# A change to a kernel

A Trainium2 kernel in raw Bass. Each change is traced through the code before it is run; then its result is given, and at the end why.

## The inputs

From the reference program:

~~~python
D_MODEL = 1024
BATCH = 1
SEQ = 1024
DEPTH = 1
DEC_BATCH = 8
DEC_SEQ = 8
PAST_LEN = 256
PAGE_SIZE = 128
HEAD_DIM = 64
N_HEADS = D_MODEL // HEAD_DIM
H_A = (3 * N_HEADS) // 8
G_B = N_HEADS // 4
H_C = N_HEADS - H_A - G_B
W_A = H_A * HEAD_DIM
W_B = G_B * HEAD_DIM
W_C = H_C * HEAD_DIM
MIX_WIDTH = W_A + W_B + W_C
GDN_CONV = 4
GDN_CHUNK = 64
CHUNK = 128
FOX_QBLOCK = 128
D_FF = 2816
FFN_CONV = 3
N_IN = 4 * W_A + 2 * H_A + 2 * W_B + 3 * W_C + H_C
EPS = 1e-6
NEG_INF = -1e30
kernel_name = 'hymba_gdn_gmlp_fox_convffn_step'
~~~

The reference program's inputs, by name, type and shape:

~~~text
x_prompt: float32 [1, 1024, 1024]
x_sample: float32 [8, 8, 1024]
state_gdn_conv: float32 [1, 8, 3, 1152]
state_gdn_S: float32 [1, 8, 6, 64, 64]
cache_fox_k: float32 [1, 20, 128, 6, 64]
cache_fox_v: float32 [1, 20, 128, 6, 64]
cache_fox_logf: float32 [1, 20, 128, 6]
state_ffn_conv: float32 [1, 8, 2, 5632]
page_table: int32 [8, 2]
c_prompt: float32 [1, 1024]
c_sample: float32 [8, 1024]
w_ada: float32 [1, 1024, 6144]
b_ada: float32 [1, 6144]
g_pre_mix: float32 [1, 1024]
g_post_mix: float32 [1, 1024]
g_pre_ffn: float32 [1, 1024]
g_post_ffn: float32 [1, 1024]
w_in: float32 [1, 1024, 3218]
w_out: float32 [1, 1024, 1024]
gdn_conv_w: float32 [1, 4, 1152]
gdn_A_log: float32 [1, 6]
gdn_dt_bias: float32 [1, 6]
gdn_norm_g: float32 [1, 64]
chunk_ln_g: float32 [1, 256]
chunk_ln_b: float32 [1, 256]
chunk_w_s: float32 [1, 4, 128, 128]
chunk_b_s: float32 [1, 4, 128]
fox_f_bias: float32 [1, 6]
w_up: float32 [1, 1024, 5632]
ffn_conv_w: float32 [1, 3, 5632]
w_down: float32 [1, 2816, 1024]
~~~

## The kernel

This version passes the check below. Parts that the changes do not touch are left out, as marked.

~~~python
from contextlib import ExitStack
import concourse.bass as bass
import numpy as np
from concourse import mybir
F32 = mybir.dt.float32
BF16 = mybir.dt.bfloat16
F32R = mybir.dt.float32r
I32 = mybir.dt.int32
ACT = mybir.ActivationFunctionType
ALU = mybir.AluOpType
AX = mybir.AxisListType
P = 128
# ... lines 13 to 15 left out
NT = SEQ // P
NBATCH = 8
# ... lines 18 to 21 left out
H_A, G_B, H_C = 6, 4, 6
W_A, W_B, W_C = H_A * HD, G_B * HD, H_C * HD
PAIRS = H_A // 2
# ... lines 25 to 49 left out
C_CAUS = C_ROW48 + H_C * SSEQ
# ... lines 51 to 61 left out
def constants():
# ... lines 63 to 73 left out
    for h in range(H_C):
# ... lines 75 to 109 left out
    same = i // SSEQ == j // SSEQ
# ... lines 111 to 119 left out
class Chain:
    def __init__(self, eng, sem, base=0):
        self.eng, self.sem, self.base, self.n = eng, sem, base, 0
    def link(self, ins, K=None):
        self.n += 1
        ins.then_inc(self.sem, 1)
        if K:
            wait_apart(self.eng, K, (self.sem, self.base + self.n))
        else:
            self.eng.wait_ge(self.sem, self.base + self.n)
# ... lines 130 to 132 left out
    for sem, n in waits:
        eng.wait_ge(sem, n)
def after(eng, sem, n):
    if not (isinstance(n, int) and n <= 0):
        eng.wait_ge(sem, n)
# ... lines 138 to 143 left out
    def sem(name, ahead=0):
        taken.append(nc.alloc_semaphore(name=name))
        if ahead:
            nc.sync.sem_inc(taken[-1], ahead)
        return taken[-1]
# ... lines 149 to 171 left out
def token_projection(nc, ctx, K):
    with ExitStack() as own:
        sem = stage_semaphores(nc, own)
        sb = lambda n, s, d=F32: own.enter_context(nc.sbuf_tensor(n, s, d))
# ... lines 176 to 202 left out
        st = sb("tp_st", [P, 6])
# ... lines 204 to 333 left out
            def split(r):
                s, i = r // 4, r % 4
                n = TM_PARTS[s][1]
                pool.wait_ge(whi_set, r + 1)
                pool.tensor_tensor(weights(s)[:, 1, 2 * i:2 * i + 2], raw[:, r % 2, :, 0:n], weights(s)[:, 0, 2 * i:2 * i + 2],
                                   ALU.subtract).then_inc(wlo_p, 1)
# ... lines 340 to 356 left out
        def _(pe):
            def turn(t):
# ... lines 359 to 361 left out
                for kk in range(KD):
                    last = pe.transpose(psX[:, kk, 0:n], xt[0:n, t % 2, kk * P:(kk + 1) * P], K.ident[0:n, 0:n])
# ... lines 364 to 448 left out
            def split(r):
                s, i = r // 4, r % 4
                n = TM_PARTS[s][1]
                act.wait_ge(raw_in[r % 2], 16 * (r // 2 + 1))
                if s == 2:
                    act.wait_ge(z_mm, NTT)
                act.activation(weights(s)[:, 0, 2 * i:2 * i + 2], raw[:, r % 2, :, 0:n], ACT.Copy).then_inc(whi_set, 1)
# ... lines 456 to 491 left out
        def _(dve):
# ... lines 493 to 502 left out
            def split(r):
                s, i = r // 4, r % 4
                n = TM_PARTS[s][1]
                dve.wait_ge(whi_set, r + 1)
                dve.tensor_tensor(weights(s)[:, 1, 2 * i:2 * i + 2], raw[:, r % 2, :, 0:n], weights(s)[:, 0, 2 * i:2 * i + 2],
                                  ALU.subtract).then_inc(wlo_d, 1)
# ... lines 509 to 516 left out
            def h(t):
# ... lines 518 to 522 left out
                else:
                    chain = Chain(dve, h_chain)
                    for n, (o, a, b, op) in enumerate(made):
                        ins = dve.tensor_tensor(o, a, b, op)
                        if n == len(made) // 2 - 1:
                            chain.link(ins)
                    ins.then_inc(h_set, 1)
            def moments(t):
                n = ROWS[t]
                dve.wait_ge(z_out, t + 1)
                ln.link(dve.bn_stats(st[0:n], uv[0:n, t % 2, W_B:2 * W_B]))
                dve.bn_aggr(mv[0:n, 0:2], st[0:n]).then_inc(ln_var, 1)
            def layernorm(t):
# ... lines 536 to 540 left out
                ln.link(dve.tensor_scalar(v, v, mv[0:n, 0:1], mv[0:n, 3:4], ALU.subtract, ALU.mult))
                ln.link(dve.tensor_tensor(v, v, lng[0:n], ALU.mult))
                dve.tensor_tensor(v, v, lnb[0:n], ALU.add).then_inc(vln_set, 1)
            def gated(t):
# ... lines 545 to 549 left out
                oc.link(dve.tensor_tensor(o.rearrange("p (g d) -> p g d", g=G_B),
# ... lines 551 to 578 left out
def feature_projection(nc, ctx, K):
    with ExitStack() as own:
        sem = stage_semaphores(nc, own)
        sb = lambda n, s, d=F32: own.enter_context(nc.sbuf_tensor(n, s, d))
# ... lines 583 to 621 left out
        def _(sp):
# ... lines 623 to 629 left out
            for i in range(FT):
# ... lines 631 to 633 left out
                if i == 1:
                    sp.wait_ge(row_dve, 10)
                    sp.dma_start(K.rows[R_LNB:R_LNB + H_A], logf[0:H_A]).then_inc(row_in, 16)
                    sp.dma_start(K.logf_out, logf[64:64 + H_C]).then_inc(k_out, 16)
                    sp.dma_start(K.scr_nd, K.rows[64:64 + H_C, 0:SEQ]).then_inc(k_out, 16)
# ... lines 639 to 718 left out
            def split(i):
                pool.wait_ge(w_hi_set, i + 1)
                after(pool, fm_mm, i - 1)
                pool.tensor_tensor(w_lo[:, i % 2], wf[:, i % 2], w_hi[:, i % 2], ALU.subtract).then_inc(w_lo_set, 1)
# ... lines 723 to 735 left out
        def _(act):
            act.wait_ge(zero_set, 3)
            def split(i):
                act.wait_ge(w_in[i % 2], 16 * (i // 2 + 1))
                after(act, fm_mm, i - 1)
                act.activation(w_hi[:, i % 2], wf[:, i % 2], ACT.Copy).then_inc(w_hi_set, 1)
# ... lines 742 to 764 left out
            chain = Chain(act, row_act)
# ... lines 766 to 772 left out
            chain.link(act.activation(x[:, SEQ:TOK], sample, ACT.Identity, bias=bias[:, 0:1]))
            act.sem_inc(fm_out, 1)
            chain.link(act.activation(e, x, ACT.Abs))
            chain.link(act.activation(e, e, ACT.Exp, scale=-1.0))
            act.activation(nexpA[32:64], bias[32:64, 1:2], ACT.Exp)
            chain.link(act.activation(e, e, ACT.Ln, bias=1.0))
# ... lines 779 to 789 left out
                    act.wait_ge(r_out, 16 * NQK)
                    act.activation(ln[:], ln[:], ACT.Ln).then_inc(ln_set, 1)
                act.wait_ge(fm_mm, i + 1)
                scale = HD ** -0.5 if c < PAIRS else 1.0
                for o, z in thirds(K.qkc[:, c], ps[i % 2]):
                    act.activation(o, z, ACT.Copy, scale=scale)
                act.activation(K.qkc[:, c, SEQ:TOK], ps[i % 2][:, 2, REST:REST + NSAMP], ACT.Copy, scale=scale).then_inc(fm_out, 1)
                if i + 2 < FT:
                    split(i + 2)
            act.wait_ge(row_tm, NT + 1)
            act.activation(K.ec[:], K.tm[:, :, 2 * H_A:5 * H_A], ACT.Exp)
            act.wait_ge(row_mm, NT + 2)
            act.activation(K.gl[:], psR[:, 0:PAIRS * 16].rearrange("p (j n) -> p j n", j=PAIRS), ACT.Exp).then_inc(fin, 1)
        @block.vector
        def _(dve):
            dve.wait_ge(small_in, 80)
            def conv(i):
                k = i % 2
                chain = Chain(dve, conv_chain, i * 6)
                yp = yb[:, i % 3, 0:SEQ]
                ys = yb[:, i % 3, SEQ:TOK].rearrange("p (b s) -> p b s", s=SSEQ)
                dve.wait_ge(fm_out, i + 2)
                dve.wait_ge(halo_set, i + 1)
                after(dve, q_out[i % 3], 16 * (i // 3))
                for tap in range(TAPS_A):
                    w = cw[:, i, tap:tap + 1]
                    a, b = zp[:, k, tap:tap + SEQ], zs[:, k, :, tap:tap + SSEQ]
                    if tap == 0:
                        one = dve.tensor_scalar(yp, a, w, None, ALU.mult)
                        two = dve.tensor_scalar(ys, b, w, None, ALU.mult)
                    else:
                        one = dve.scalar_tensor_tensor(yp, a, w, yp, ALU.mult, ALU.add)
                        two = dve.scalar_tensor_tensor(ys, b, w, ys, ALU.mult, ALU.add)
                    if tap < TAPS_A - 1:
                        one.then_inc(conv_chain, 1)
                        chain.n += 1
                        chain.link(two)
                two.then_inc(conv_set, 1)
            def norm(a):
                after(dve, r_out, 16 * a)
                for p, (c, w) in enumerate(PIECES):
                    dve.wait_ge(n_mm, 3 * a + p + 1)
                    dve.tensor_scalar(rb[:, c:c + w], N_BANK[p][0:2, 0:w], EPS, float(HD) if a < PAIRS else 1.0, ALU.add, ALU.mult)\
                        .then_inc(r_set, 1)
            chain = Chain(dve, row_dve)
            x, e = rowx[:], rowe[:]
            r = slice(32, 32 + H_A)
            f = slice(64, 64 + H_C)
            dve.wait_ge(row_act, 4)
            dve.memset(K.rows[96:128, :], 0.0)
            chain.link(dve.scalar_tensor_tensor(K.rows[32:64, :], x[32:64], 0.0, e[32:64], ALU.max, ALU.add))
            chain.link(dve.scalar_tensor_tensor(logf[64:96], x[64:96], 0.0, e[64:96], ALU.min, ALU.subtract))
            chain.link(dve.scalar_tensor_tensor(logf[0:32], x[0:32], 0.0, e[0:32], ALU.min, ALU.subtract))
            chain.link(dve.tensor_scalar(K.rows[32:64, :], K.rows[32:64, :], nexpA[32:64], -1.0, ALU.mult, ALU.mult))
            chain.link(dve.tensor_scalar(K.rows[64:96, :], logf[64:96], -1.0, None, ALU.mult))
            chain.link(dve.tensor_copy(x[32:32 + H_A], K.rows[r, :]))
            chain.link(dve.tensor_copy(x[64:64 + H_C], K.rows[f, :]))
            chain.link(dve.tensor_tensor_scan(K.rows[r, :], reset[r], x[r], 0.0, ALU.mult, ALU.add))
            chain.link(dve.tensor_tensor_scan(K.rows[f, :], reset[f], x[f], 0.0, ALU.mult, ALU.add))
            g = K.rows[r, 0:SEQ].rearrange("p (t n) -> p t n", n=P)
            dve.tensor_tensor(K.rows[96:96 + H_A, 0:SEQ].rearrange("p (t n) -> p t n", n=P),
                              g[:, :, P - 1:P].broadcast_to([H_A, NT, P]), g, ALU.subtract)
            g = K.rows[r, SEQ:TOK].rearrange("p (t n) -> p t n", n=SSEQ)
            chain.link(dve.tensor_tensor(K.rows[96:96 + H_A, SEQ:TOK].rearrange("p (t n) -> p t n", n=SSEQ),
                                         g[:, :, SSEQ - 1:SSEQ].broadcast_to([H_A, NBATCH, SSEQ]), g, ALU.subtract))
            for i in range(FT_A):
                conv(i)
                if 0 < i <= NQK:
                    norm(i - 1)
            for t in range(NT + 1):
                n = P if t < NT else NSAMP
                dve.wait_ge(row_mm, t + 1)
                dve.tensor_copy(K.tm[0:n, t], (psR, psN)[t % 2][0:n, 0:5 * H_A]).then_inc(row_tm, 1)
def forgetting_attention(nc, ctx, K):
    with ExitStack() as own:
        sem = stage_semaphores(nc, own)
        sb = lambda n, s, d=F32: own.enter_context(nc.sbuf_tensor(n, s, d))
        UNITS = PAIRS * NT
        QC = 2 * P
        nb = sb("fa_nb", [P, 2, 2, SEQ])
# ... lines 870 to 882 stand in the diff
        table = sb("ca_table", [1, NBATCH * NPAGE], I32)
        kp = sb("ca_k", [P, 2, PAIRS, PAST])
        vp = sb("ca_v", [P, 2, NPAGE, W_C])
        vo = sb("ca_vo", [SSEQ, 2, W_C])
        dn = sb("ca_dn", [R, 2, KEYS])
        qb = sb("ca_q", [P, 2, PAIRS, R])
        pc = sb("ca_p", [R, KEYS])
        ptc = sb("ca_pt", [P, NPAGE + 1, R])
        stc = sb("ca_st", [R, 4])
        dgc = sb("ca_dg", [R, R])
        own48 = sb("ca_own48", [R, NBATCH, SSEQ])
        (table_in, ca_clear, ca_q, own_mm, own_set, ca_dn, ca_s, ca_max, ca_p, ca_dg, ca_t, ca_pt, ca_v, ca_hi, ca_lo) = (
            sem("ca_" + n) for n in "table_in clear q own_mm own_set dn s max p dg t pt v hi lo".split())
        page_in = [sem("ca_page_in0"), sem("ca_page_in1")]
        LOADS = 16 * (3 * NPAGE + 1)
        FIRST = 2
        OUT = 512 - PAIRS * NSAMP
        rows_of = [slice(0, HD), slice(HD, P)]
        free = [(psO[1], rows_of[0]), (psO[0], rows_of[1])]
        groups = []
        for u in range(UNITS):
            for hh in range(2):
                for b in range(0, u % NT + 1, 4):
                    groups.append((u, hh, b, min(4, u % NT + 1 - b)))
        group_of = {g[:3]: n for n, g in enumerate(groups)}
        on_dve = [n % 2 == 1 for n in range(len(groups))]
        done_act = [sum(not d for d in on_dve[:n + 1]) for n in range(len(groups))]
        done_dve = [sum(on_dve[:n + 1]) for n in range(len(groups))]
        block = own.enter_context(nc.Block())
        def transposed(eng, n):
            if on_dve[n]:
                eng.wait_ge(pt_dve, done_dve[n])
            else:
                eng.wait_ge(pt_act, done_act[n])
        def spread(eng, n):
            u, hh, b, size = groups[n]
            q, i = u // 2, u % NT
            eng.wait_ge(t_mm, n + 1)
            if q >= 2:
                eng.wait_ge(pv_mm, 2 * (q - 2) + hh + 1)
            dst, src = pt[:, hh, q % 2, b:b + size, (i % 2) * P:(i % 2 + 1) * P], psT[n % 2][:, 0:size, :]
            if on_dve[n]:
                eng.tensor_copy(dst, src).then_inc(pt_dve, 1)
            else:
                eng.activation(dst, src, ACT.Copy).then_inc(pt_act, 1)
        def output(eng, q, hh):
            j, m = q // (NT // 2), q % (NT // 2)
            at = rows_of[hh], 5 + j, slice(m * QC, (m + 1) * QC)
            src = psO[hh][rows_of[hh], 0:QC]
            if eng is nc.scalar:
                eng.wait_ge(pv_mm, 2 * q + hh + 1)
                eng.activation(K.h_hi[at], src, ACT.Copy).then_inc(o_act, 1)
            else:
                eng.wait_ge(o_act, 2 * q + hh + 1)
                eng.tensor_tensor(K.h_lo[at], src, K.h_hi[at], ALU.subtract).then_inc(o_dve, 1)
        def mine(u, dve):
            return [n for n, g in enumerate(groups) if g[0] == u and on_dve[n] == dve]
        @block.sync
        def _(sp):
            def decays(j):
                for hh in range(2):
                    after(sp, max_set, 2 * NT * (j - 1))
                    sp.dma_start(nb[:, j % 2, hh], K.scr_nd[2 * j + hh:2 * j + hh + 1].broadcast_to([P, SEQ])).then_inc(nb_in[j % 2], 16)
            def pages(b):
                k, t = b % 2, SEQ + b * SSEQ
                after(sp, ca_v, b - 1)
                for pg in range(NPAGE):
                    v = sp.value_load(table[0:1, b * NPAGE + pg:b * NPAGE + pg + 1], min_val=0, max_val=NPOOL - 1)
                    rows = slice(pg * PAGE, (pg + 1) * PAGE)
                    sp.dma_start(kp[:, k, :, rows], K.ckT[bass.ds(v, 1)].rearrange("a p j n -> (a p) j n")).then_inc(page_in[k], 16)
                    sp.dma_start(vp[:, k, pg, :], K.cv[bass.ds(v, 1)].rearrange("a p n -> (a p) n")).then_inc(page_in[k], 16)
                    src = K.clf[bass.ds(v, 1)].rearrange("a p n -> (a p) n").unsqueeze(1).broadcast_to([H_C, SSEQ, PAGE])
                    sp.dma_start(dn[:, k, rows], src).then_inc(page_in[k], 16)
                sp.dma_start(vo[:, k], K.scr_v[t:t + SSEQ]).then_inc(page_in[k], 16)
            sp.dma_start(table[:], K.page_table).then_inc(table_in, 16)
            decays(0)
            sp.wait_ge(table_in, 16)
            pages(0)
            decays(1)
            for b in range(1, NBATCH):
                pages(b)
                if b == 3:
                    decays(2)
        @block.gpsimd
# ... lines 967 to 978 stand in the diff
                j, i = u // NT, u % NT
                n = (i + 1) * P
                after(pe, max_set, 2 * u)
                for c in range(0, n, 512):
                    w = min(512, n - c)
                    for hh in range(2):
                        r = rows_of[hh]
                        pe.matmul(psS[hh][:, c:c + w], K.qkc[r, j, i * P:(i + 1) * P], K.qkc[r, PAIRS + j, c:c + w],
                                  start=True, stop=(c + w < n))
                for hh in range(2):
# ... lines 989 to 1002 stand in the diff
                for hh in range(2):
                    for u in (2 * q, 2 * q + 1):
                        for b in range(0, u % NT + 1, 4):
                            transposed(pe, group_of[u, hh, b])
                after(pe, o_dve, 2 * q)
                for b in range(2 * m + 2):
                    c = P if b == 2 * m + 1 else 0
                    for hh in range(2):
                        last = pe.matmul(psO[hh][rows_of[hh], c:QC], K.vx[:, b, (2 * j + hh) * HD:(2 * j + hh + 1) * HD], pt[:, hh, q % 2, b, c:QC],
                                         start=(b == 0), stop=(b == 2 * m + 1))
                        if b == 2 * m + 1:
                            last.then_inc(pv_mm, 1)
            def scores_c(b):
                pe.wait_ge(page_in[b % 2], LOADS * (b // 2 + 1))
                pe.wait_ge(ca_q, H_C * (b + 1))
                if b == 0:
                    pe.wait_ge(own_set, 1)
                ps = psO[1][0:R]
                for w, c in ((PAST, 0), (SSEQ, PAST)):
                    for j in range(PAIRS):
                        k = kp[:, b % 2, j, :] if c == 0 else K.qkc[:, PAIRS + j, SEQ + b * SSEQ:SEQ + (b + 1) * SSEQ]
                        last = pe.matmul(ps[:, c:c + w], qb[:, b % 2, j, :], k, start=(j == 0), stop=(j == PAIRS - 1))
                last.then_inc(ca_s, 1)
            def turn_c(b):
                pe.wait_ge(ca_dg, b + 1)
                for c in range(2 * NPAGE):
                    ps, rows = free[c % 2]
                    pe.matmul(ps[rows, c // 2 * R:(c // 2 + 1) * R], pc[:, c * HD:(c + 1) * HD], dgc[:], start=True, stop=True)
                pe.matmul(psO[1][0:SSEQ, NPAGE * R:(NPAGE + 1) * R], pc[:, PAST:KEYS], dgc[:], start=True, stop=True).then_inc(ca_t, 1)
            def values_c(b):
                pe.wait_ge(ca_pt, 3 * (b + 1))
                for j in range(PAIRS):
                    for c in range(NPAGE + 1):
                        for e in range(2):
                            h = 2 * j + e
                            ps, rows = free[e]
                            n = P if c < NPAGE else SSEQ
                            v = (vp[:, b % 2, c] if c < NPAGE else vo[:, b % 2])[:, h * HD:(h + 1) * HD]
                            o = OUT + j * NSAMP + b * SSEQ
                            last = pe.matmul(ps[rows, o:o + SSEQ], v, ptc[0:n, c, h * SSEQ:(h + 1) * SSEQ],
                                             start=(c == 0), stop=(c == NPAGE))
                last.then_inc(ca_v, 1)
            pe.wait_ge(c16_set, 1)
            pe.matmul(psO[1][0:R, 0:NSAMP], K.cst[64:64 + H_C, C_ROW48:C_ROW48 + R], K.rows[64:64 + H_C, SEQ:TOK], start=True, stop=True)\
                .then_inc(own_mm, 1)
            for u in range(UNITS + 2):
                if u < UNITS:
                    scores(u)
                if 1 <= u <= UNITS:
                    turn(u - 1)
                if u >= 3 and u % 2 == 1:
                    values((u - 3) // 2)
                b, step = divmod(u - FIRST, 3)
                if 0 <= b < NBATCH:
                    (scores_c, turn_c, values_c)[step](b)
        @block.scalar
        def _(act):
            def exp(u, hh):
                n = (u % NT + 1) * P
                act.wait_ge(max_set, 2 * u + hh + 1)
                p = pb[:, u % 2, hh, 0:n]
                act.activation(p, p, ACT.Exp, bias=st[:, u % 2, hh, 1:2], accum_out=st[:, u % 2, hh, 2:3]).then_inc(p_set, 1)
            def exp_c(b):
                act.wait_ge(ca_max, b + 1)
                act.activation(pc[:], pc[:], ACT.Exp, bias=stc[:, 1:2], accum_out=stc[:, 2:3]).then_inc(ca_p, 1)
            def spread_c(b):
                act.wait_ge(ca_t, b + 1)
                after(act, ca_v, b)
                for ps, rows in free:
                    act.activation(ptc[rows, 0:NPAGE], ps[rows, 0:NPAGE * R].rearrange("p (c r) -> p c r", c=NPAGE), ACT.Copy)\
                        .then_inc(ca_pt, 1)
                act.activation(ptc[0:SSEQ, NPAGE], psO[1][0:SSEQ, NPAGE * R:(NPAGE + 1) * R], ACT.Copy).then_inc(ca_pt, 1)
            for u in range(UNITS + 2):
                before = mine(u - 1, False) if 0 < u <= UNITS else []
                half = len(before) // 2
                for hh in range(2):
                    if u < UNITS:
                        exp(u, hh)
                    for n in (before[:half], before[half:])[hh]:
                        spread(act, n)
                if (u - FIRST) % 3 == 2 and 0 <= (u - FIRST) // 3 < NBATCH:
                    spread_c((u - FIRST) // 3)
                if u >= 3 and u % 2 == 1:
                    output(act, (u - 3) // 2, 0)
                    output(act, (u - 3) // 2, 1)
                b, step = divmod(u - FIRST, 3)
                if step == 0 and 0 <= b < NBATCH:
                    exp_c(b)
            act.wait_ge(ca_v, NBATCH)
            for ps, rows in free:
                act.activation(K.h_hi[rows, 5:8, SEQ:TOK], ps[rows, OUT:512].rearrange("p (j t) -> p j t", j=PAIRS), ACT.Copy)\
                    .then_inc(ca_hi, 1)
        @block.vector
        def _(dve):
            dve.tensor_copy(c16[:], K.cst[:, C_ID:C_ID + 2 * P]).then_inc(c16_set, 1)
            chain = Chain(dve, at_chain)
            def maximum(u, hh):
                j, i = u // NT, u % NT
                n = (i + 1) * P
                if i == 0:
                    dve.wait_ge(nb_in[j % 2], 32 * (j // 2 + 1))
                dve.wait_ge(s_mm, 2 * u + hh + 1)
                if u >= 2:
                    dve.wait_ge(t_mm, group_of[u - 2, hh, i_last(u - 2)] + 1)
                chain.link(dve.tensor_tensor_reduce(pb[:, u % 2, hh, 0:n], psS[hh][:, 0:n], nb[:, j % 2, hh, 0:n], 1.0, -3e38,
                                                    ALU.add, ALU.max, st[:, u % 2, hh, 0:1]))
                dve.tensor_scalar(st[:, u % 2, hh, 1:2], st[:, u % 2, hh, 0:1], -1.0, None, ALU.mult).then_inc(max_set, 1)
            def i_last(u):
# ... lines 1111 to 1118 stand in the diff
                dve.tensor_scalar(dn[:, b % 2, PAST:KEYS], own48[:, b], dn[:, b % 2, PAST - 1:PAST], None, ALU.add).then_inc(ca_dn, 1)
            def maximum_c(b):
                dve.wait_ge(ca_dn, b + 1)
                dve.wait_ge(ca_s, b + 1)
                after(dve, ca_t, b)
                chain.link(dve.tensor_tensor_reduce(pc[:], psO[1][0:R, 0:KEYS], dn[:, b % 2], 1.0, -3e38, ALU.add, ALU.max, stc[:, 0:1]))
                dve.tensor_scalar(stc[:, 1:2], stc[:, 0:1], -1.0, None, ALU.mult).then_inc(ca_max, 1)
            def scale_c(b):
                dve.wait_ge(ca_p, b + 1)
                chain.link(dve.reciprocal(stc[:, 3:4], stc[:, 2:3]))
                dve.tensor_scalar(dgc[:], K.ident[0:R, 0:R], stc[:, 3:4], None, ALU.mult).then_inc(ca_dg, 1)
            caus = K.cst[0:R, C_CAUS:C_CAUS + SSEQ].unsqueeze(1).broadcast_to([R, NBATCH, SSEQ])
            dve.wait_ge(own_mm, 1)
            chain.link(dve.tensor_tensor(own48[:], psO[1][0:R, 0:NSAMP].rearrange("p (b s) -> p b s", s=SSEQ), caus, ALU.add))
            dve.sem_inc(own_set, 1)
            one = K.cst[0:R, C_TRI + P - 1:C_TRI + P].broadcast_to([R, PAST])
            for u in range(UNITS + 2):
                b, step = divmod(u - FIRST, 3)
                if u < UNITS:
                    maximum(u, 0)
                    maximum(u, 1)
                if step == 1 and 0 <= b < NBATCH:
                    scale_c(b)
                if 1 <= u <= UNITS:
                    for n in mine(u - 1, True):
                        spread(dve, n)
                if u < UNITS:
                    scale(u, 0)
                    scale(u, 1)
                if u >= 3 and u % 2 == 1:
                    output(dve, (u - 3) // 2, 0)
                    output(dve, (u - 3) // 2, 1)
                if step == 0 and 0 <= b < NBATCH:
                    if b == 0:
                        decay_c(0)
                    maximum_c(b)
                if step == 2 and 0 <= b < NBATCH - 1:
                    decay_c(b + 1)
            for e, (ps, rows) in enumerate(free):
                dve.wait_ge(ca_hi, e + 1)
                dve.tensor_tensor(K.h_lo[rows, 5:8, SEQ:TOK], ps[rows, OUT:512].rearrange("p (j t) -> p j t", j=PAIRS),
                                  K.h_hi[rows, 5:8, SEQ:TOK], ALU.subtract).then_inc(ca_lo, 1)
def delta_rule(nc, ctx, K):
    with ExitStack() as own:
        sem = stage_semaphores(nc, own)
        sb = lambda n, s, d=F32: own.enter_context(nc.sbuf_tensor(n, s, d))
        H, G3, NP, NG = H_A, 3, NT + 1, (NT + 2) // 2
        SEQ_OF = [NT] + list(range(NT))
        SIZE = [NSAMP] + [P] * NT
        START = [t * P for t in SEQ_OF]
        GROUP = [[0]] + [[2 * g - 1, 2 * g] for g in range(1, NG)]
        BANK = ((0, 0, 2), (1, 0, 2), (0, 1, 1), (1, 1, 1))
        dc = sb("dr_cst", [P, D_END])
        id16 = sb("dr_id16", [P, P], BF16)
        mk16 = sb("dr_mk16", [P, 4, P], BF16)
        mk8 = sb("dr_mk8", [NSAMP, 4, NSAMP], BF16)
        stg = sb("dr_stg", [P, 3, FT_A, P])
        la = sb("dr_la", [P, 3, H, 2, P])
        ko = sb("dr_ko", [P, NP, H, HD])
        bv = sb("dr_bv", [P, NP, H, HD])
        bm = sb("dr_bm", [96, 2, 16, 16])
        bt = sb("dr_bt", [96, NG, 16, 16])
        btT = sb("dr_btT", [96, 2, 16, 16])
        bx = sb("dr_bx", [96, 256])
        td = sb("dr_td", [P, NP, 2, H, 16])
        T = sb("dr_T", [P, 2, H, P])
        TT = sb("dr_TT", [P, 2, H, P])
        X = sb("dr_X", [P, H, P])
        ot = sb("dr_ot", [P, 2, H, P])
        R = sb("dr_R", [P, H, HD])
        oq = sb("dr_oq", [P, H, HD])
        vn = sb("dr_vn", [P, H, HD])
        osb, oo, sq = (stg[:, k, 2 * PAIRS:FT_A, :].rearrange("p w (a d) -> p (w a) d", a=2) for k in range(3))
        tok = sb("dr_tok", [P, 2, W_A + W_B])
        ss = sb("dr_ss", [P, 3, H])
        mhalf = sb("dr_mhalf", [P, H])
        S = sb("dr_S", [P, PAIRS, HD])
        S2 = sb("dr_S2", [P, PAIRS, HD])
        S0 = sb("dr_S0", [P, PAIRS, NBATCH, HD])
        pick = dc[0:NSAMP, D_SEL:D_SEL + 2 * NBATCH * HD].rearrange("p (w b d) -> p w b d", w=2, b=NBATCH)
# ... lines 1199 to 1206 left out
        (ex_set, ex0_set, x_mm, x_set, y_mm, t_set, tt_set, tt6_set, kq_mm, r_set, r_chain, oq_set, vn_mm, vn_set, s_mm, o_mm,
         s2_set, s_set, osb_set, sq_set, red_set, rn_chain, rn_set, oo_set, og_set, ot_mm, h_set, hh_set) = (
            sem("dr_" + n) for n in ("ex_set ex0_set x_mm x_set y_mm t_set tt_set tt6_set kq_mm r_set r_chain oq_set vn_mm vn_set s_mm "
# ... lines 1210 to 1223 left out
        def substitute(eng, g):
            nb = H * blocks(GROUP[g][0]) * len(GROUP[g])
            k = g % 2
            chain = Chain(eng, sub_chain, 30 * g)
# ... lines 1228 to 1230 left out
            for r in range(15):
# ... lines 1232 to 1234 left out
                chain.link(eng.tensor_tensor(x, m[:, r, r + 1:16].unsqueeze(2).broadcast_to([nb, left, done]),
                                             w[:, r, 0:done].unsqueeze(1).broadcast_to([nb, left, done]), ALU.mult))
                chain.link(eng.tensor_tensor(rest, rest, x, ALU.subtract))
# ... lines 1238 to 1396 left out
        def _(pe):
            def turn_kv(i):
                n = SIZE[i]
                pe.wait_ge(g_in[i % 3], 16 * (i // 3 + 1))
                for w, ps in ((1, bank_k), (2, bank_v)):
                    after(pe, kv_out, 2 * (i - 1) + w)
                    for j in range(PAIRS):
                        last = pe.transpose(ps[0:n, j * P:(j + 1) * P], stg[:, i % 3, w * PAIRS + j, 0:n], K.ident)
# ... lines 1405 to 1509 left out
            def outputs(i):
# ... lines 1511 to 1513 left out
                if i:
# ... lines 1515 to 1520 left out
                    last.then_inc(s_mm, 1)
# ... lines 1522 to 1525 left out
            def turn_out(i):
# ... lines 1527 to 1530 left out
                for j in range(PAIRS):
                    pe.transpose(C[0][:, j * n:(j + 1) * n], flat(oo[0:n])[:, j * P:(j + 1) * P], K.ident[0:n, 0:n])
                for j in range(2):
                    last = pe.transpose(C[1][:, j * n:(j + 1) * n], tok[0:n, i % 2, W_A + j * P:W_A + (j + 1) * P], K.ident[0:n, 0:n])
# ... lines 1535 to 1547 left out
            def sample_turn():
                pe.wait_ge(sk_set, 1)
                for w in range(2):
                    for j in range(PAIRS):
                        last = pe.transpose(C[1 + w][0:NSAMP, j * P:(j + 1) * P], kqT[:, j, 1 - w, :], K.ident)
# ... lines 1553 to 1601 left out
        def _(act):
            act.wait_ge(dc_in, 16)
            act.activation(id16[:], K.ident, ACT.Copy)
# ... lines 1605 to 1682 left out
        def _(dve):
# ... lines 1684 to 1709 left out
            def residual(i):
# ... lines 1711 to 1720 left out
                rc.link(last)
# ... lines 1722 to 1747 left out
            def state(i):
                dve.wait_ge(s_mm, i)
# ... lines 1750 to 1791 left out
def output_projection(nc, ctx, K):
    with ExitStack() as own:
        sem = stage_semaphores(nc, own)
        sb = lambda n, s, d=F32: own.enter_context(nc.sbuf_tensor(n, s, d))
# ... lines 1796 to 1856 left out
        def _(pe):
# ... lines 1858 to 1868 left out
            def turn(t):
# ... lines 1870 to 1872 left out
                for kk in range(KD):
                    last = pe.transpose(psX[:, kk, 0:n], xn[0:n, t % 2, kk * P:(kk + 1) * P], K.ident[0:n, 0:n])
# ... lines 1875 to 1906 left out
        def _(dve):
# ... lines 1908 to 1924 left out
            def h2(t):
# ... lines 1926 to 1930 left out
                else:
                    chain = Chain(dve, h2_chain)
                    for n, (o, a, b, op) in enumerate(made):
                        ins = dve.tensor_tensor(o, a, b, op)
                        if n == len(made) // 2 - 1:
                            chain.link(ins)
# ... lines 1937 to 1942 left out
def ffn_up(nc, ctx, K, yT):
    with ExitStack() as own:
        sem = stage_semaphores(nc, own)
        sb = lambda n, s, d=F32: own.enter_context(nc.sbuf_tensor(n, s, d))
# ... lines 1947 to 1959 left out
        w_hi_set, w_lo_set, small_in, mm, out, halo, chain_s, gelu_set, y_set, zero_set, st_out = (sem("fu_" + n) for n in (
            "w_hi_set w_lo_set small_in mm out halo chain gelu_set y_set zero_set st_out").split())
# ... lines 1962 to 2005 left out
            def split(i, k):
                pool.wait_ge(w_hi_set, i + 1)
                after(pool, mm, i - 1)
                pool.tensor_tensor(w_lo[:, k], wu[:, k], w_hi[:, k], ALU.subtract).then_inc(w_lo_set, 1)
# ... lines 2010 to 2031 left out
            def split(i, k):
                act.wait_ge(w_in[k], 8 * (i - k) + 16)
                after(act, mm, i - 1)
                act.activation(w_hi[:, k], wu[:, k], ACT.Copy).then_inc(w_hi_set, 1)
# ... lines 2036 to 2059 left out
        def _(dve):
            dve.wait_ge(small_in, 32)
            def conv(j, k):
                i = 2 * j + k
                chain = Chain(dve, chain_s, i * 4)
# ... lines 2065 to 2069 left out
                for tap in range(TAPS_F):
# ... lines 2071 to 2078 left out
                    if tap < TAPS_F - 1:
                        one.then_inc(chain_s, 1)
                        chain.n += 1
                        chain.link(two)
# ... lines 2083 to 2095 left out
        sem = stage_semaphores(nc, own)
        sb = lambda n, s, d=F32: own.enter_context(nc.sbuf_tensor(n, s, d))
# ... lines 2098 to 2249 left out
def build(nc, A, O):
    K = Kernel()
    with ExitStack() as ctx:
        sb = lambda stack, n, s, d=F32, side="left": stack.enter_context(nc.sbuf_tensor(n, s, d, side=side))
        sem = lambda n: ctx.enter_context(nc.semaphore(n))
        K.x, K.cT, K.w_ada, K.b_ada, K.cst_d, K.gpre_d = A["x"], A["cT"], A["w_ada"], A["b_ada"], A["cst"], A["gpre"]
        K.dcst_d = A["dcst"]
        K.w_tm_d, K.gn_d, K.lng_d, K.lnb_d, K.wsT_d, K.wsT8_d, K.bs_d = (A[n] for n in "w_tm gn lng lnb wsT wsT8 bs".split())
        K.w_fm_d, K.gprev_d, K.gconv_d, K.bias_d, K.reset_d = (A[n] for n in "w_fm gprev gconv bias reset".split())
        K.page_table, K.ckT, K.cv, K.clf, K.s0_d = (A[n] for n in "page_table ckT cv clf s0".split())
        K.w_out_d, K.gpost_d, K.w_up_d, K.fprev_d, K.fconv_d, K.w_down_d = (
            A[n] for n in "w_out gpost w_up fprev fconv w_down".split())
        K.y, K.v_out, K.chunk_v, K.p_gconv, K.s_gconv, K.k_out, K.logf_out, K.p_S, K.s_S, K.p_fconv, K.s_fconv = (
            O[n] for n in "y v chunk_v p_gconv s_gconv k logf p_S s_S p_fconv s_fconv".split())
        K.scr = nc.dram_tensor("scr_mod", (NSEQ, 6 * D), F32).ap()
        K.scr_x = nc.dram_tensor("scr_x1", (TOK, D), F32).ap()
        K.scr_tok = nc.dram_tensor("scr_tok", (TOK, W_A + W_B), F32).ap()
        K.scr_qkv = nc.dram_tensor("scr_qkv", (P, FT_A, TOK), F32).ap()
        scr_la = nc.dram_tensor("scr_la", (NT + 1, 2, H_A * (P * P + P)), F32).ap()
        K.la_at = lambda i, n, a: head_squares(scr_la[i, a], n)
        K.la_blocks = lambda i, n: diagonal_blocks(scr_la[i, 1], n)
        K.scr_T = nc.dram_tensor("scr_T", (2, NT + 1, 8 * H_A, 256), F32).ap()
        K.scr_v = nc.dram_tensor("scr_v", (TOK, W_C), F32).ap()
        K.scr_nd = nc.dram_tensor("scr_nd", (H_C, SEQ), F32).ap()
        K.cst_in = sem("cst_in")
        with ExitStack() as mixer, ExitStack() as up:
# ... lines 2276 to 2280 left out
            K.ident, K.tri = K.cst[:, C_ID:C_ID + P], K.cst[:, C_TRI:C_TRI + P]
# ... lines 2282 to 2308 left out
OUTS = {
    "y": (TOK, D), "v": (TOK, W_C), "chunk_v": (NSAMP, W_B), "p_gconv": (P, FT_A, TAPS_A - 1),
    "s_gconv": (P, FT_A, NBATCH, TAPS_A - 1), "k": (P, PAIRS, TOK), "logf": (H_C, TOK), "p_S": (P, PAIRS, HD),
    "s_S": (P, PAIRS, NBATCH, HD), "p_fconv": (P, 2 * KF, TAPS_F - 1), "s_fconv": (P, 2 * KF, NBATCH, TAPS_F - 1),
}
def kernel(**inputs):
# ... lines 2315 to 2320 left out
    o = np.cumsum([0, 3 * W_A, H_A, H_A, W_A, 2 * W_B, W_C, W_C, W_C, H_C])
    qkv_a, beta, decay, gate, uv, qc, kc, vc, forget = (w_in[:, o[i]:o[i + 1]] for i in range(9))
    narrow = np.zeros((D, P), np.float32)
    narrow[:, 0:H_A], narrow[:, 32:32 + H_A], narrow[:, 64:64 + H_C] = beta, decay, forget
    bias = np.zeros((P, 2), np.float32)
    bias[32:32 + H_A, 0], bias[64:64 + H_C, 0] = a["gdn_dt_bias"][0], a["fox_f_bias"][0]
# ... lines 2327 to 2333 left out
    before = lambda s: np.ascontiguousarray(s.reshape(*s.shape[:2], -1, P).transpose(3, 2, 0, 1))
# ... lines 2335 to 2372 left out
    k = r["k"].transpose(2, 1, 0).reshape(TOK, H_C, HD)
    v = r["v"].reshape(TOK, H_C, HD)
# ... lines 2375 to 2377 left out
    return (
        r["y"][:SEQ].reshape(1, SEQ, D), r["y"][SEQ:].reshape(NBATCH, SSEQ, D),
        c(rows(r["p_gconv"])), c(r["p_S"].transpose(1, 0, 2).reshape(1, 1, H_A, HD, HD)),
        c(k[:SEQ].reshape(*pg, H_C, HD)), c(v[:SEQ].reshape(*pg, H_C, HD)), c(lf[:SEQ].reshape(*pg, H_C)),
        c(back(rows(r["p_fconv"]))),
        c(srows(r["s_gconv"])), c(r["s_S"].transpose(2, 1, 0, 3).reshape(1, NBATCH, H_A, HD, HD)),
        c(k[SEQ:].reshape(*smp, H_C, HD)), c(v[SEQ:].reshape(*smp, H_C, HD)), c(lf[SEQ:].reshape(*smp, H_C)),
        c(r["chunk_v"].reshape(*smp, W_B)), c(back(srows(r["s_fconv"]))),
    )
~~~

## The check

Each version is built for the chip and then run in the instruction-level simulator with its race detector on. The run must end, and the outputs must be finite and agree with the reference within bounds. A version can fail by a data race, a semaphore race, a deadlock, NaN or inf, wrong values, a read of memory that it has not written, or a refusal by the build. The simulator fills memory that was never written with NaN and refuses most reads of bytes that still belong to an earlier tile. The race detector takes semaphore waits and drains, with what follows from them, as order. Queue order serves between TensorE's matmuls and transposes, except in the row-tile case below; on another engine it does not order a compute instruction's write after an earlier compute instruction's read, whatever the distance. It also counts as data races, when nothing orders them, two engines on one PSUM bank and 32-partition quadrant, reads included; two matmuls from different row tiles of one tiling mode into one bank and quadrant; and two Pool instructions in which different Q7 cores both read or both write the same 16 partitions, the cores being counted from each operand's start partition. A wait on an engine's compute instruction covers its earlier compute instructions. Most reads of SBUF or PSUM bytes last written under another tensor's name are refused, padding included.

## Change 1, to the kernel above

~~~diff
--- before.py
+++ after.py
@@ -870,13 +870,12 @@
         pb = sb("fa_p", [P, 2, 2, SEQ])
         pt = sb("fa_pt", [P, 2, 2, NT, QC])
         st = sb("fa_st", [P, 2, 2, 4])
-        dg = sb("fa_dg", [P, 2, 2, P])
         c16 = sb("fa_c16", [P, 2 * P], BF16)
         psS = [own.enter_context(nc.psum_tensor(f"fa_psS{i}", [P, SEQ], F32)) for i in range(2)]
         psT = [own.enter_context(nc.psum_tensor(f"fa_psT{i}", [P, 4, P], F32)) for i in range(2)]
         psO = [own.enter_context(nc.psum_tensor(f"fa_psO{i}", [P, 512], F32)) for i in range(2)]
-        c16_set, s_mm, at_chain, max_set, p_set, t_mm, pt_act, pt_dve, pv_mm, dg_set, o_act, o_dve = (
-            sem("fa_" + n) for n in "c16_set s_mm at_chain max_set p_set t_mm pt_act pt_dve pv_mm dg_set o_act o_dve".split())
+        c16_set, s_mm, at_chain, max_set, p_set, t_mm, pt_act, pt_dve, pv_mm, inv_set, n_set, o_act, o_dve = (
+            sem("fa_" + n) for n in "c16_set s_mm at_chain max_set p_set t_mm pt_act pt_dve pv_mm inv_set n_set o_act o_dve".split())
         nb_in = [sem("fa_nb_in0"), sem("fa_nb_in1")]
         R = H_C * SSEQ
         KEYS = PAST + SSEQ
@@ -967,12 +966,23 @@
         def _(pool):
             pool.memset(qb[:], 0.0).then_inc(ca_clear, 1)
             pool.wait_ge(ca_clear, 1)
-            for b in range(NBATCH):
+            def queries(b):
                 t = SEQ + b * SSEQ
                 after(pool, ca_s, b - 1)
                 for h in range(H_C):
                     r = rows_of[h % 2]
                     pool.tensor_copy(qb[r, b % 2, h // 2, h * SSEQ:(h + 1) * SSEQ], K.qkc[r, h // 2, t:t + SSEQ]).then_inc(ca_q, 1)
+            def normalise(u, hh):
+                n = (u % NT + 1) * P
+                pool.wait_ge(inv_set, 2 * u + hh + 1)
+                p = pb[:, u % 2, hh, 0:n]
+                pool.tensor_scalar(p, p, st[:, u % 2, hh, 3:4], None, ALU.mult).then_inc(n_set, 1)
+            for u in range(UNITS):
+                if u % 3 == 0:
+                    queries(u // 3)
+                    pool.wait_ge(ca_q, H_C * (u // 3 + 1))
+                normalise(u, 0)
+                normalise(u, 1)
         @block.tensor
         def _(pe):
             def scores(u):
@@ -989,14 +999,13 @@
                     pe.matmul(psS[hh][:, i * P:n], c16[:, 0:P], c16[:, P:2 * P], start=False, stop=True).then_inc(s_mm, 1)
             def turn(u):
                 for hh in range(2):
-                    pe.wait_ge(dg_set, 2 * u + hh + 1)
+                    pe.wait_ge(n_set, 2 * u + hh + 1)
                     for b in range(0, u % NT + 1, 4):
                         n = group_of[u, hh, b]
                         if n >= 2:
                             transposed(pe, n - 2)
                         for x in range(groups[n][3]):
-                            last = pe.matmul(psT[n % 2][:, x, :], pb[:, u % 2, hh, (b + x) * P:(b + x + 1) * P], dg[:, u % 2, hh, :],
-                                             start=True, stop=True)
+                            last = pe.transpose(psT[n % 2][:, x, :], pb[:, u % 2, hh, (b + x) * P:(b + x + 1) * P], K.ident)
                         last.then_inc(t_mm, 1)
             def values(q):
                 j, m = q // (NT // 2), q % (NT // 2)
@@ -1111,8 +1120,7 @@
                 return (u % NT) // 4 * 4
             def scale(u, hh):
                 dve.wait_ge(p_set, 2 * u + hh + 1)
-                chain.link(dve.reciprocal(st[:, u % 2, hh, 3:4], st[:, u % 2, hh, 2:3]))
-                dve.tensor_scalar(dg[:, u % 2, hh, :], K.ident, st[:, u % 2, hh, 3:4], None, ALU.mult).then_inc(dg_set, 1)
+                dve.reciprocal(st[:, u % 2, hh, 3:4], st[:, u % 2, hh, 2:3]).then_inc(inv_set, 1)
             def decay_c(b):
                 dve.wait_ge(page_in[b % 2], LOADS * (b // 2 + 1))
                 chain.link(dve.tensor_tensor_scan(dn[:, b % 2, 0:PAST], one, dn[:, b % 2, 0:PAST], 0.0, ALU.mult, ALU.subtract))
~~~

### Trace

1. The hunks, in order.
- Hunk 1: drops SBUF tensor `dg`; replaces semaphore `dg_set` with `inv_set` and `n_set`.
- Hunk 2: Pool's loop becomes `queries(b)` plus a new `normalise(u, hh)`, which scales `pb[:, u % 2, hh, 0:n]` in place by `st[..., 3:4]`. It touches `qb`, `ca_s`, `ca_q`, `inv_set` and `n_set`.
- Hunk 3: `turn` waits on `n_set` and writes `psT[n % 2][:, x, :]` with `pe.transpose(..., K.ident)` instead of a matmul against `dg`.
- Hunk 4: DVE `scale` keeps only the reciprocal, which now increments `inv_set`; one `chain.link` on `at_chain` goes.

2. Numbers. NT = 8, PAIRS = 3, UNITS = 24, NBATCH = 8, FIRST = 2. `u % 3 == 0` gives u = 0, 3, ..., 21, so `queries(0..7)` all run. `ca_q` ends at 48, which meets `scores_c(7)`'s `H_C * 8`. `inv_set` and `n_set` each reach 48, and `turn(23)` with hh = 1 waits for 48. The counts agree. `Chain` counts its own links, so the removed link leaves `at_chain` consistent; its wait guarded only the removed `dg` write.

3. Can the interleaved Pool queue deadlock? `queries(b)` stands before `normalise(3b)` and waits `ca_s >= b - 1`, meaning `scores_c(b - 2)`. PE issues `scores_c(c)` at iteration u = 2 + 3c, so `scores_c(b - 2)` sits at u = 3b - 4.
- Before it PE runs `turn(3b - 5)`, needing `normalise(3b - 5)`, which Pool issued before `queries(b)`.
- It also needs `ca_q >= 6(b - 1)`, from `queries(b - 2)`, already issued.
- In the other direction, `scores_c(b)` at u = 3b + 2 needs `queries(b)`, issued before `normalise(3b)`.
- b = 0 and 1: `after` skips the wait. b = 2: waits `scores_c(0)` at PE u = 2, behind `turn(1)`; Pool has issued up to `normalise(5)`. b = 7: waits `scores_c(5)` at u = 17, behind `turn(16)`; Pool has issued up to `normalise(20)`.

4. Do those earlier `normalise` calls themselves finish? `normalise(3b - 1)` needs `scale(3b - 1)`, hence `exp(3b - 1)` and PE's `scores(3b - 1)`, which lies after `scores_c(b - 2)` at u = 3b - 4 and `scores_c(b - 1)` lies at u = 3b - 1, after `scores` and `turn(3b - 2)`. Before `scores(3b - 1)` PE needs only `normalise(3b - 3)` and `queries(b - 2)`. DVE at iteration u needs `turn(u - 1)` for its `spread` before `scale(u)`, and `turn(u - 1)` needs `normalise(u - 1)`, from `scale(u - 1)` one iteration back. ACT's `exp(u, 1)` follows spreads of u - 1, the same dependence. Every edge points backward, so no cycle forms.

5. Is `pb` ordered? Writers and readers of slot (u % 2, hh), in turn:
- DVE `tensor_tensor_reduce` writes, `chain.link` waits, then `max_set` is incremented.
- ACT `exp` waits `max_set >= 2u + hh + 1`, rewrites, and increments `p_set`.
- DVE `scale` waits `p_set`, and the reciprocal increments `inv_set`.
- Pool waits `inv_set >= 2u + hh + 1`, so through DVE's wait it follows ACT's write; it increments `n_set`.
- PE waits `n_set >= 2u + hh + 1` and reads.
- `maximum(u + 2, hh)` waits `t_mm >= group_of[u, hh, i_last(u)] + 1`, the last transpose group, which followed `n_set`. For u = 0, hh = 1 the group is 1 and the wait is 2. For u = 7, `i_last` = 4, the second group of that head.
Each semaphore has one incrementing engine, so a count names one instruction. The chain is closed.

6. Is `st` ordered? Column 3 is written by the reciprocal for u and read by Pool after `inv_set`. The next write, `scale(u + 2, hh)`, follows `maximum(u + 2, hh)` on DVE, whose `t_mm` wait follows PE's `n_set` wait, which follows Pool's read. Column 2 is read by the reciprocal and rewritten by `exp(u + 2)`, which waits `max_set`; that increment follows the same `t_mm` wait, which descends from `inv_set`. The removed link loses nothing there. Pool reads only column 3, written under `fa_st` before the first read.

7. The Pool core rule, for `queries`. Copies with h even read `K.qkc` partitions 0:64 with cores 0-3; with h odd they read partitions 64:128, also counted as cores 0-3 from the start partition. The same partitions always meet the same cores, and `qb` writes behave alike. The memset uses all 128 partitions and is closed by `pool.wait_ge(ca_clear, 1)`.

8. The same rule with `normalise` beside `queries`. `normalise` starts at partition 0 with 128 partitions, so core k serves partitions 16k to 16k + 15. An odd-h copy has core 0 on partitions 64-79, where `normalise` has core 4. Both read and both write those partitions, so unordered neighbours would count as a race if the rule goes by partition alone.
- Copy then `normalise`: `pool.wait_ge(ca_q, H_C * (u // 3 + 1))` waits for all six copies. For u = 0 it waits 6, for u = 21 it waits 48. This direction is closed.
- `normalise` then copy: `queries(1)` follows `normalise(2, 1)` directly, and `after(pool, ca_s, 0)` emits no wait. For b = 2 the wait `ca_s >= 1` descends from `n_set` only up to `turn(1)`, value 4, while `normalise(5, 1)` is increment 12. No printed line makes Pool wait on `n_set`.
- `normalise(2, 1)`'s own wait, `inv_set >= 6`, covers earlier normalisations but not itself.
- The Trainium skill, GPSIMD Engine Reference, states that each core starts the next Pool instruction once its own share is done, so consecutive Pool instructions are no barrier between cores.
So `normalise(2, 1)` (cores 4-7 on partitions 64-127 of `pb` and `st`) and the h = 1 copy of `queries(1)` (cores 0-3 on partitions 64-127 of `K.qkc` and `qb`) are unordered. The bytes differ, but the check's wording names the same 16 partitions, not the same bytes. The even-h copies map cores identically to `normalise` and do not conflict.

9. Consecutive `normalise` calls use the same core mapping and different `pb` slices, so that pair is clear.

10. Legality. Pool's `tensor_scalar` touches SBUF only, with a pointer scalar from partition 0. The transpose is fp32 in and out, [128, 128] into 512 bytes of a one-bank `psT`, the form used at `psX[:, kk, 0:n]`. Nothing accumulates in `psT`, and `transposed(pe, n - 2)` still guards each bank against its reader. SBUF shrinks by 2 KiB per partition.

11. Values. The old matmul gave out[k, q] = pb[q, k] × inv[q]. Scaling row q by inv[q] and transposing gives the same product in fp32.

12. Weighing. Deadlock, semaphore counts, data ordering on `pb` and `st`, legality and values all close. The one open fault is step 8: `normalise(2, 1)` followed by the partition-64 copy in `queries(1)` with no wait between them, present on every schedule and repeated for b = 2 to 7. It fails the check if the Pool rule applies by partition across tensors, as worded; were it limited to shared bytes, the version would pass. The forecast is a data race at `queries(1)`.

Verdict before the run: it fails with a data race (chance of passing: 27 in 100).

### Result

The version failed with a data race.

~~~text
RaceCondition: Serialization hazard (Pool instruction with Q7 core 4 reading SBUF partitions 64-79 then Pool instruction with Q7 core 0 reading SBUF partitions 64-79): the earlier instruction is Pool instruction #123 and engine Pool is only synchronized with Pool instructions through #121 when the current instruction issues; two Q7 cores both reading, or both writing, the same 16 SBUF partitions at the same time can corrupt data and hang the Pool engine (seen on trn2 hardware). Make the Pool engine wait for the earlier instruction's completion before it issues the current one.
Earlier instruction:
I-4182 :  PL TensorScalarPtr wait:S[fa_inv_set]>=6 out=[dt.float32@fa_p_set+1024:[[4096, 128], [1, 384]]] in=[dt.float32@fa_p_set+1024:[[4096, 128], [1, 384]], dt.float32@fa_st_set+7:[[16, 128], [1, 1]]] op0=AluOpType.mult reverse0=False op1=AluOpType.bypass reverse1=False apply_transpose=False is_tensor_scalar_addr=False is_scalar_tensor_tensor=False is_tensor_tensor_scan=False negate_second_output=False  update:S[fa_n_set]++1
Current instruction:
I-4184 :  PL TensorCopy out=[dt.float32@ca_q_set+18584:[[288, 64], [1, 8]]] in=[dt.float32@qkc_set+418824:[[6528, 64], [1, 8]]]  update:S[ca_q]++1
~~~

## Trying a fix

Step 8 found this: I-4182, waiting `fa_inv_set` >= 6, is `normalise(2, 1)`; I-4184 is the h = 1 copy of `queries(1)`. Core 4 and core 0 both read partitions 64-79. A wait on `n_set` for 2u before every later `queries` call closes all seven places.

~~~diff
--- before.py
+++ after.py
@@ -980,4 +980,5 @@
             for u in range(UNITS):
                 if u % 3 == 0:
+                    after(pool, n_set, 2 * u)
                     queries(u // 3)
                     pool.wait_ge(ca_q, H_C * (u // 3 + 1))
~~~

Before `queries(1)` Pool waits for 6, the increment of `normalise(2, 1)`; before `queries(7)` it waits for 42. Pool has already issued every counted instruction, so no wait waits on a later one, and `after` skips u = 0. The `ca_q` wait closes the other direction. No space or count changes. The remaining risk is a second fault in the transposes or the `pb` ordering that this one hid, which the printed waits make small. Chance of passing: 90 in 100.

The patched version passed the check.

The pass confirms that `after(pool, n_set, 2 * u)` closes the reported hazard and that no second fault hid behind it in the simulator; the patched version was not run on a chip. It does not show that all seven places needed the wait, since the failing run stopped at the first. The patch cures the fault, keeps the whole change, and gives up the overlap of each later `queries` call with the preceding `normalise`.

## Why change 1 failed

The rule comes from the check and the message: two Pool instructions in which different Q7 cores, counted from each operand's start partition, both read or both write the same 16 partitions must be ordered, even on different tensors.

Before the change these copies neighboured only each other, with equal mappings, and the memset, closed by `pool.wait_ge(ca_clear, 1)`.

The message reports corruption and hangs on trn2; this pair was not run there.

The trace in hindsight. Step 8 decided the verdict and named the exact pair. Its clause that `inv_set >= 6` "covers earlier normalisations" claims too much: that wait reaches back through DVE and PE only to `normalise(1, 1)`, so `normalise(2, 0)` was uncovered too. Step 4's "ACT's `exp(u, 1)` follows spreads of u - 1" holds for one spread, and only where u - 1 has two ACT groups; with one group `half` is 0 and `exp(u, 1)` is issued before it, a weaker dependence that leaves the conclusion standing. The message settles step 12's doubt: the rule goes by partition, not by shared bytes. The repeats for b = 2 to 7 were not reached by the failing run; the patched version orders them as well. The trace named no second fault, and the patched version's pass agrees with the conclusions of steps 3, 5, 6 and 11. Step 10 took the dtype of `K.ident` from the left-out declaration of `K.cst`.

To carry over. When a change interleaves Pool instructions whose operands start at different partitions, such as 0 and 64, count the Q7 cores from each operand's start partition. Where different cores both read, or both write, the same 16 partitions, check that a wait, direct or through other engines, or an explicit drain on Pool, covers the earlier instruction's completion before the later one issues. This holds whichever kind comes first, for pairs that are not neighbours too, and even when they touch different tensors. Where the partitions do not overlap, or the same core serves them in both, this rule asks for no wait.
